# Rescheduling of the fused hybrid layer: input row statistics, last query-norm chain, spill and frame reload, Strassen weight sums, and the opening transposes

A Trainium2 kernel in raw Bass, reviewed for correctness before it was run.

## The reference

~~~python
import jax, jax.numpy as jnp
from jax import lax
import numpy as np
D_MODEL = 2048
BATCH = 1
SEQ = 1024
DEPTH = 1
CHUNK = 64
N_META = 16
D_MIX = D_MODEL
POOL_WIDTH = D_MIX // 2
POOL_WINDOWS = (2, 4, 8, 16)
POOL_GROUP = POOL_WIDTH // len(POOL_WINDOWS)
ATTN_WIDTH = D_MIX - POOL_WIDTH
HEAD_DIM = 64
N_Q_HEADS = ATTN_WIDTH // HEAD_DIM
N_KV_HEADS = max(1, N_Q_HEADS // 8)
GQA_GROUP = N_Q_HEADS // N_KV_HEADS
KV_WIDTH = N_KV_HEADS * HEAD_DIM
WINDOW = 128
WINDOW_CHUNKS = WINDOW // CHUNK
EPS = 1e-6
NEG_INF = -1e30
IN_COLS = 2 * POOL_WIDTH + ATTN_WIDTH + 2 * KV_WIDTH + ATTN_WIDTH
SPLITS = [POOL_WIDTH,
          2 * POOL_WIDTH,
          2 * POOL_WIDTH + ATTN_WIDTH,
          2 * POOL_WIDTH + ATTN_WIDTH + KV_WIDTH,
          2 * POOL_WIDTH + ATTN_WIDTH + 2 * KV_WIDTH]
kernel_name = "hymba_pool_swa_sink_hybrid"
def _rmsnorm(x, g):
    xf = x.astype(jnp.float32)
    y = xf * lax.rsqrt(jnp.mean(xf * xf, axis=-1, keepdims=True) + EPS)
    return (y * g.astype(jnp.float32)).astype(x.dtype)
def _multiscale_pool(v, pool_w, pool_scale):
    b, l, c = v.shape
    vf = v.astype(jnp.float32)
    cs = jnp.cumsum(vf, axis=1)
    t = jnp.arange(l)
    outs = []
    for gi, w in enumerate(POOL_WINDOWS):
        sl = slice(gi * POOL_GROUP, (gi + 1) * POOL_GROUP)
        cg = cs[..., sl]
        lower = jnp.pad(cg, ((0, 0), (w, 0), (0, 0)))[:, :l]
        cnt = jnp.minimum(t + 1, w).astype(jnp.float32)[None, :, None]
        outs.append((cg - lower) / cnt - vf[..., sl])
    d = jnp.stack(outs, axis=2)
    mixed = jnp.einsum('blgc,gcd->blgd', d, pool_w.astype(jnp.float32))
    return (mixed.reshape(b, l, c) * pool_scale.astype(jnp.float32)).astype(v.dtype)
def _gqa_sink_attend(q, k, v, mask, sinks):
    s = jnp.einsum('bcqhgd,bckhd->bchgqk', q.astype(jnp.float32),
                   k.astype(jnp.float32)) * (HEAD_DIM ** -0.5)
    s = jnp.where(mask[None, :, None, None, None, :], s, NEG_INF)
    sink = jnp.broadcast_to(sinks.astype(jnp.float32)[None, None, :, :, None, None],
                            s.shape[:-1] + (1,))
    p = jax.nn.softmax(jnp.concatenate([s, sink], axis=-1), axis=-1)[..., :-1]
    o = jnp.einsum('bchgqk,bckhd->bcqhgd', p, v.astype(jnp.float32))
    return o.astype(q.dtype)
def _attention_branch(q, k, v, q_norm_g, k_norm_g, sinks):
    b, l, _ = q.shape
    s_len = l - N_META
    n_chunks = s_len // CHUNK
    q = _rmsnorm(q.reshape(b, l, N_KV_HEADS, GQA_GROUP, HEAD_DIM), q_norm_g)
    k = _rmsnorm(k.reshape(b, l, N_KV_HEADS, HEAD_DIM), k_norm_g)
    v = v.reshape(b, l, N_KV_HEADS, HEAD_DIM)
    sk = sinks.reshape(N_KV_HEADS, GQA_GROUP)
    o_meta = _gqa_sink_attend(q[:, None, :N_META], k[:, None, :N_META], v[:, None, :N_META],
                              jnp.ones((1, N_META), dtype=bool), sk)
    qc = q[:, N_META:].reshape(b, n_chunks, CHUNK, N_KV_HEADS, GQA_GROUP, HEAD_DIM)
    def band(t):
        meta = jnp.broadcast_to(t[:, None, :N_META], (b, n_chunks, N_META) + t.shape[2:])
        chunks = t[:, N_META:].reshape(b, n_chunks, CHUNK, N_KV_HEADS, HEAD_DIM)
        parts = [meta]
        for off in range(WINDOW_CHUNKS - 1, 0, -1):
            parts.append(jnp.pad(chunks, ((0, 0), (off, 0), (0, 0), (0, 0), (0, 0)))[:, :n_chunks])
        parts.append(chunks)
        return jnp.concatenate(parts, axis=2)
    cidx = jnp.arange(n_chunks)[:, None]
    mask_parts = [jnp.ones((n_chunks, N_META), dtype=bool)]
    for off in range(WINDOW_CHUNKS - 1, 0, -1):
        mask_parts.append(jnp.broadcast_to(cidx >= off, (n_chunks, CHUNK)))
    mask_parts.append(jnp.ones((n_chunks, CHUNK), dtype=bool))
    mask = jnp.concatenate(mask_parts, axis=1)
    o_real = _gqa_sink_attend(qc, band(k), band(v), mask, sk)
    return jnp.concatenate([o_meta.reshape(b, N_META, ATTN_WIDTH),
                            o_real.reshape(b, s_len, ATTN_WIDTH)], axis=1)
def setup_inputs(seed: int = 0) -> dict:
    key = jax.random.key(seed)
    ks = jax.random.split(key, 10)
    f32 = jnp.float32
    x = jax.random.normal(ks[0], (BATCH, SEQ, D_MODEL), f32)
    meta_tokens = jax.random.normal(ks[1], (N_META, D_MODEL), f32)
    norm_g = 1.0 + 0.02 * jax.random.normal(ks[2], (DEPTH, D_MODEL), f32)
    w_in = jax.random.normal(ks[3], (DEPTH, D_MODEL, IN_COLS), f32) * D_MODEL ** -0.5
    pool_w = jax.random.normal(ks[4], (DEPTH, len(POOL_WINDOWS), POOL_GROUP, POOL_GROUP), f32) * POOL_GROUP ** -0.5
    pool_scale = 1.0 + 0.02 * jax.random.normal(ks[5], (DEPTH, POOL_WIDTH), f32)
    q_norm_g = 1.0 + 0.02 * jax.random.normal(ks[6], (DEPTH, HEAD_DIM), f32)
    k_norm_g = 1.0 + 0.02 * jax.random.normal(ks[7], (DEPTH, HEAD_DIM), f32)
    sinks = 0.5 * jax.random.normal(ks[8], (DEPTH, N_Q_HEADS), f32)
    w_out = jax.random.normal(ks[9], (DEPTH, D_MIX, D_MODEL), f32) * D_MIX ** -0.5
    return {"x": x, "meta_tokens": meta_tokens, "norm_g": norm_g, "w_in": w_in,
            "pool_w": pool_w, "pool_scale": pool_scale, "q_norm_g": q_norm_g,
            "k_norm_g": k_norm_g, "sinks": sinks, "w_out": w_out}
def reference(x, meta_tokens, norm_g, w_in, pool_w, pool_scale, q_norm_g, k_norm_g, sinks, w_out):
    b, _, d = x.shape
    meta = jnp.broadcast_to(meta_tokens[None].astype(x.dtype), (b, N_META, d))
    h = jnp.concatenate([meta, x], axis=1)
    for layer in range(DEPTH):
        hn = _rmsnorm(h, norm_g[layer])
        proj = hn @ w_in[layer]
        pv, pg, q, k, v, ag = jnp.split(proj, SPLITS, axis=-1)
        pool_out = _multiscale_pool(pv, pool_w[layer], pool_scale[layer])
        attn_out = _attention_branch(q, k, v, q_norm_g[layer], k_norm_g[layer], sinks[layer])
        mixed = jnp.concatenate([jax.nn.silu(pg) * pool_out,
                                 jax.nn.silu(ag) * attn_out], axis=-1)
        h = h + mixed @ w_out[layer]
    return h[:, N_META:]
_drawn_inputs = setup_inputs
def setup_inputs(seed=0):
    import zlib
    import numpy as np
    out = dict(_drawn_inputs(seed))
    spreads = {}
    factors = {'meta_tokens': 2.816,
     'norm_g': 5.44,
     'pool_scale': 7.857,
     'q_norm_g': 8.0,
     'k_norm_g': 8.0,
     'sinks': 8.0}
    for name, (base, spread) in spreads.items():
        noise = np.random.default_rng([zlib.crc32(name.encode()), seed]).standard_normal(out[name].shape)
        drawn = base * np.exp(spread * noise) if base else spread * noise
        out[name] = __import__('jax').numpy.asarray(drawn.astype(out[name].dtype))
    for name, factor in factors.items():
        out[name] = (out[name] * factor).astype(out[name].dtype)
    return out
~~~

## The kernel before

This version passed the check below.

Parts that the change does not touch are left out, as marked.

~~~python
from contextlib import ExitStack
import concourse.bass as bass
from concourse import mybir
P = 128
D = 2048
KT = D // P
META = 16
SEQ = 1024
HALF = 512
HALVES = SEQ // HALF
COLS = META + HALF
SUB = 272
ROW, META_AT = 576, 48
SPANS = ((slice(0, SUB), slice(SUB, COLS)), (slice(META, COLS),))
SPANS_BY = (0, 2, 3)
CHUNK = 64
NCH = HALF // CHUNK
HD = 64
PAIRS = 8
KVH = 2
GROUPS = 4
QUAD = 4
BAND = META + CHUNK
KEYS = BAND + CHUNK
EPS = 1e-6
MASKED = -1e30
ONE = 1
BLK = 512
TILE_BLKS = 4
RAW = 4
SPLIT = 4
LEAD = 3
KV_BLKS = 2 * TILE_BLKS
Q_BLKS = PAIRS * TILE_BLKS
G_BLKS = 6 * TILE_BLKS
IN_BLKS = KV_BLKS + Q_BLKS + GROUPS * G_BLKS
ROWT = HALF // P
UNITS = 4
FIRST_SPLITS = ({0: (0,), 3: (1, 2), 7: (3, 4), 11: (5, 6), 15: (7,)},
                {3: (3,), 7: (4,), 11: (5, 6), 15: (7,)})
FIRST_LOADS = ((0, 2), (2, 4), (4, 8), (8, 12), (12, 16))
Q4, P1, Q5, P2, Q6, Q7, Q3 = range(7)
HK = KT // 2
PASSES = 2
PASS = 7 * HK
OUT_AT = HALVES * IN_BLKS
OUT_BLKS = PASSES * PASS
# ... lines 48 to 50 left out
C_ID, C_BLK, C_MASK = 0, 128, 256
C_INVW = C_MASK + KEYS
C_EPS = C_INVW + GROUPS
C_N = C_EPS + 1
V_SCALE, V_SINK, V_GQ, V_GK, V_G = 0, 8, 16, 17, 18
V_N = V_G + KT
PAD = 324
def hymba_layer(nc, xcat, norm_g, w_in, w_out, pool_w, vecs, consts, out):
    f32, f32r, bf16 = mybir.dt.float32, mybir.dt.float32r, mybir.dt.bfloat16
    ACT = mybir.ActivationFunctionType
    ALU = mybir.AluOpType
    AX = mybir.AxisListType
    ctx = ExitStack()
    with ctx:
        def sb(name, shape, dt=f32):
            return ctx.enter_context(nc.sbuf_tensor(name, shape, dt))
        def sem(name):
            return ctx.enter_context(nc.semaphore(name))
        mx0 = nc.dram_tensor("mx0", (KT, P, HALF), f32).ap()
        wsum = nc.dram_tensor("wsum", (4, PASSES, D // 2, BLK), f32).ap()
# ... lines 71 to 83 left out
        def sbi(name, shape, dt=f32):
            return inner.enter_context(nc.sbuf_tensor(name, shape, dt))
# ... lines 86 to 168 left out
        R = [ctx.enter_context(nc.psum_tensor(f"R{i}", [P, BLK], f32)) for i in range(3)]
        S = ctx.enter_context(nc.psum_tensor("S", [P, 2, BLK], f32))
        PT = ctx.enter_context(nc.psum_tensor("PT", [P, BLK], f32))
        OP = ctx.enter_context(nc.psum_tensor("OP", [P, 2, BLK], f32))
        O, PM = OP[:, 0, :], OP[:, 1, :]
        KB, VB = ((R[0], R[1]), (PM,)), ((R[2], O), (R[0],))
        PVB = (((R[2], R[0]), (R[1], R[2])), ((R[2],), (R[1],)))
        OV = OP[:, :, :].rearrange("p b (c s n) -> p (b c) s n", c=2, s=2)
        QB = [S[:, 0, :]] + [(R[1][:, :], R[0][:, :], O)[t % 3] for t in range(PAIRS - 1)]
        FB = ([S[:, 0, :], S[:, 1, :], PT[:, :], PM[:, :]], [S[:, 0, :], S[:, 1, :], O])
        YB = ([R[0][:, :], S[:, 0, :], S[:, 1, :], O], [R[1][:, :], R[2][:, :], PT[:, :], PM])
# ... lines 180 to 295 left out
        ME = [ONE + 2 * GROUPS * (h + 1) for h in range(HALVES)]
        OE = [ONE + GROUPS * UNITS * (h + 1) for h in range(HALVES)]
        OUT_UNITS = HALVES * GROUPS * UNITS
# ... lines 299 to 311 left out
        def _(sp):
# ... lines 313 to 321 left out
            def first_block(n, free=True):
                load_block(n, n % RAW, w_in[TILE_BLKS * (n % 2) + n // 2, :, :], free)
            def spill(q):
                sp.wait_ge(s_me, ONE + 2 * (q + 1))
                sp.wait_ge(s_oe, ONE + UNITS * (q + 1))
                for t in (2 * q, HK + 2 * q):
                    sp.dma_start(mx0[t:t + 2, :, :].rearrange("k p c -> p k c"), mixed[:, t:t + 2, :]).then_inc(s_sp, 16)
            def next_frames(q):
                sp.wait_ge(s_sp, 32 * (q + 1))
                if q:
                    sp.wait_ge(s_xc, 32 * q)
                for i in range(2):
                    t, f = HK * i + 2 * q, META + HALF + 2 * P * i
                    sp.dma_start(mixed[:, t:t + 2, :],
                                 xcat[f:f + 2 * P, q * BLK:(q + 1) * BLK].rearrange("(r p) c -> p r c", p=P)).then_inc(s_xc, 16)
            sp.dma_start(cst[:, 0:P], consts[:, 0:P]).then_inc(s_id, 16)
            sp.dma_start(x_meta, xcat[0:META, :]).then_inc(s_xmeta, 16)
# ... lines 339 to 346 left out
            first_frames(3)
            sp.dma_start(cst[:, P:C_N], consts[:, P:C_N]).then_inc(s_cst, 16)
            first_frames(4)
            for h in range(HALVES):
                h0 = h * IN_BLKS
                for n in range(RAW if h == 0 else 0, KV_BLKS):
                    load_block(h0 + n, n % RAW, w_in[TILE_BLKS * (n % 2) + n // 2, :, :])
                if h:
                    spill(GROUPS - 1)
                    for b in range(TILE_BLKS):
                        load_block(h0 + KV_BLKS + b, b % RAW, w_in[KV_BLKS + b, :, :])
                        if b == 1:
                            next_frames(GROUPS - 1)
                with sp.Fori(h, PAIRS) as j:
                    for b in range(TILE_BLKS):
                        n = KV_BLKS + j * TILE_BLKS + b
                        load_block(h0 + n, b % RAW, w_in[n, :, :])
                def group(g):
                    sp.wait_ge(s_pwl, ONE + h * GROUPS + g)
                    sp.dma_start(pw_raw.rearrange("p (a c) -> p a c", a=2),
# ... lines 367 to 377 left out
                else:
                    with sp.Fori(0, GROUPS) as g:
                        group(g)
            def residual(dst, half, r, col, signal):
                sp.dma_start(dst[:, r, :], xcat[META + half * HALF + r * P:META + half * HALF + (r + 1) * P,
                                                col * BLK:(col + 1) * BLK]).then_inc(signal, 16)
            for n in range(OUT_BLKS):
                p, s = divmod(n, PASS)
# ... lines 386 to 423 left out
            for r in range(ROWT):
                sp.wait_ge(s_c12, ROWT + r + 1)
                sp.dma_start(out[P * r:P * (r + 1), D - BLK:], c1[:, r, :]).then_inc(s_last, 16)
            sp.wait_ge(s_last, 16 * ROWT)
        @block.gpsimd
        def _(pool):
            for first in from_one:
                pool.sem_inc(first, ONE)
            pool.memset(kT[:, :], 0.0).then_inc(s_init, 1)
            pool.memset(vT[:, :], 0.0).then_inc(s_init, 1)
            pool.memset(vm[:, :, :].bitcast(f32), 0.0).then_inc(s_init, 1)
            pool.memset(pm[:, :].bitcast(f32), 0.0).then_inc(s_init, 1)
            pool.memset(pnm[:, :, :], 0.0).then_inc(s_init, 1)
            def weight_sums(kind, take, add):
                if add:
                    pool.wait_ge(s_t[kind], 64)
                elif take in (T5, T6):
                    pool.wait_ge(s_t[take], 128)
                for p in range(PASSES):
                    for i in range(2):
                        rows = slice(i * HALF, (i + 1) * HALF)
                        if take in (T5, T6):
                            src = wsum[take, p, rows, :]
                        else:
                            a, b = int(take[1]) - 1, int(take[2]) - 1
                            src = w_out[a * HK * P + i * HALF:a * HK * P + (i + 1) * HALF,
                                        (2 * p + b) * BLK:(2 * p + b + 1) * BLK]
                        if add:
                            pool.dma_start(wsum[kind, p, rows, :], src, accum_op=ALU.add).then_inc(s_t[kind], 16)
                        else:
                            pool.dma_start(wsum[kind, p, rows, :], src).then_inc(s_t[kind], 16)
            WSUMS = ((T5, "B11", False), (T5, "B12", True), (T6, T5, False), (T6, "B22", True),
                     (T4, T6, False), (T4, "B21", True), (T7, "B12", False), (T7, "B22", True))
            chained = 0
            for h in range(HALVES):
                for g in range(GROUPS):
                    for jj in range(2):
                        pool.wait_ge(s_pve, ONE + (h * GROUPS + g) * 2 + jj + 1)
                        pool.wait_ge(s_d, ONE + (h * GROUPS + g) * 2 + jj)
                        if g == 0 and jj == 0:
                            pool.wait_ge(s_rb, (2, 5)[h])
                        if h == 0:
                            pool.tensor_tensor(pv_last[:, g * 2 + jj, :], pv[jj][:, COLS - META:COLS],
                                               rb[:, COLS - META:COLS], ALU.mult).then_inc(s_pvl, 1)
                            pool.wait_ge(s_pvl, g * 2 + jj + 1)
                        scaled = slice(0 if h == 0 else META, COLS)
                        pool.tensor_tensor(pv[jj][:, scaled], pv[jj][:, scaled], rb[:, scaled], ALU.mult).then_inc(s_pvr, 1)
                        pool.wait_ge(s_pvr, ONE + (h * GROUPS + g) * 2 + jj + 1)
                        src = pv[jj]
                        for lev in range(g + 1):
                            dst = psum_w[(g - lev) % 2]
                            step, lo = 2 ** lev, 2 ** (lev + 1) - 1
                            if lev:
                                pool.wait_ge(s_add, chained)
                            ins = pool.tensor_tensor(dst[:, lo:COLS], src[:, lo:COLS],
                                                     src[:, lo - step:COLS - step], ALU.add)
                            if lev < g:
                                ins.then_inc(s_add, 1)
                                chained += 1
                            else:
                                ins.then_inc(s_sum, 1)
                            src = dst
                    weight_sums(*WSUMS[h * GROUPS + g])
            for p in range(PASSES):
                one, two = slice(2 * p * BLK, (2 * p + 1) * BLK), slice((2 * p + 1) * BLK, (2 * p + 2) * BLK)
                for r in range(ROWT):
                    pool.wait_ge(s_c11, p * ROWT + r + 1)
                    pool.dma_start(out[P * r:P * (r + 1), one], c1[:, r, :]).then_inc(s_o11, 16)
                for r in range(ROWT):
                    pool.wait_ge(s_c22, p * ROWT + r + 1)
                    pool.dma_start(out[HALF + P * r:HALF + P * (r + 1), two], c22[:, r, :]).then_inc(s_o22, 16)
                    pool.wait_ge(s_c21, p * ROWT + r + 1)
                    pool.dma_start(out[HALF + P * r:HALF + P * (r + 1), one], c21[:, r, :]).then_inc(s_o21, 16)
                for r in range(ROWT if p == 0 else 0):
                    pool.wait_ge(s_c12, r + 1)
                    pool.dma_start(out[P * r:P * (r + 1), two], c1[:, r, :]).then_inc(s_o12, 16)
            for stored, count in ((s_o11, PASSES), (s_o22, PASSES), (s_o21, PASSES), (s_o12, 1)):
                pool.wait_ge(stored, 16 * ROWT * count)
        @block.scalar
        def _(act):
            def copy(dst, src):
                return nc.scalar.activation(dst, src, ACT.Copy)
            def split_high(n4, off):
                slot = off % RAW
                act.wait_ge(s_raw[slot], 16 * (n4 + off // RAW + 1))
                if not (isinstance(n4, int) and n4 == 0 and off < SPLIT):
                    act.wait_ge(s_blk, ONE + n4 * RAW + (off - SPLIT + 1))
                copy(wh[:, slot, :], raw[:, slot, :]).then_inc(s_wh, 1)
            def first_stats(h, r):
                rows = x_rows(h, r)
                nc.scalar.activation(junk.rearrange("p (k c) -> p k c", c=BLK), rows, ACT.Square,
                                     accum_out=xss[:, r:r + 1]).then_inc(s_xsq, 1)
                act.wait_ge(s_xsq, h * ROWT + r + 1)
                root(P, r)
            def root(rows, col):
                nc.scalar.activation(xsd[0:rows, col:col + 1], xss[0:rows, col:col + 1], ACT.Sqrt,
                                     scale=1.0 / D, bias=eps[0:rows, :]).then_inc(s_xsd, 1)
            def x_high(h, k):
                act.wait_ge(s_xt, x_turn(h, k) + 1)
                if h:
                    act.wait_ge(s_blk, ONE + IN_BLKS - TILE_BLKS + k // 4 + 1)
                nc.scalar.activation(act_cols(k, slice(META, COLS))[0], FB[h][k % len(FB[h])], ACT.Copy,
                                     scale=vec[:, V_G + k:V_G + k + 1]).then_inc(s_xh, 1)
            eps = cst[:, C_EPS:C_EPS + 1]
            act.wait_ge(s_init, 1)
            nc.scalar.activation(junk[:, 0:1], kT[:, 0:1], ACT.Sqrt).then_inc(s_table, 1)
            act.wait_ge(s_table, 1)
            act.wait_ge(s_vec, 16)
            act.wait_ge(s_xg, 1)
            copy(act_cols(slice(0, KT), slice(0, META))[0], meta_g).then_inc(s_xh, 1)
            for h in range(HALVES):
                h4 = h * IN_BLKS // RAW
                for k in range(2 * h, KT):
                    x_high(h, k)
                    for off in FIRST_SPLITS[h].get(k, ()):
                        split_high(h4, off)
                if h == 0:
                    act.wait_ge(s_cst, 16)
                    for i in range(len(FIRST_LOADS)):
                        act.wait_ge(s_xf[i], 16)
                else:
                    act.wait_ge(s_xc, 32 * GROUPS)
                    act.wait_ge(s_gt[3], ONE + GROUPS)
                    act.wait_ge(s_pvr, ONE + 2 * GROUPS)
                first_stats(h, 0)
                first_stats(h, 1)
                if h == 0:
                    act.wait_ge(s_init, 5)
                else:
                    copy(kT[:, 0:CHUNK], kT[:, HALF:HALF + CHUNK]).then_inc(s_kd, 1)
                    copy(vT[:, 0:CHUNK], vT[:, HALF:HALF + CHUNK]).then_inc(s_kd, 1)
                act.wait_ge(s_mix, ONE + h * GROUPS * 2)
                copy(ones_r, cst[:, C_BLK:C_BLK + P]).then_inc(s_ones, 1)
                for s in range(5, KV_BLKS):
                    split_high(h4, s + LEAD)
                    if s < 7:
                        first_stats(h, s - 3)
                if h == 0:
                    act.wait_ge(s_xm, 1)
                    root(META, ROWT)
                else:
                    act.wait_ge(s_me, ME[0])
                    act.wait_ge(s_oe, OE[0])
                def r_columns():
                    act.wait_ge(s_xrs, (2, 3)[h])
                    for r in range(ROWT):
                        copy(r_col[:, r, :], xrs[:, r:r + 1].to_broadcast([P, P])).then_inc(s_rc, 1)
                        nc.scalar.activation(e_col[:, r, :], xsd[:, r:r + 1].to_broadcast([P, P]), ACT.Square,
                                             scale=EPS ** 0.5).then_inc(s_rc, 1)
                    if h == 0:
                        copy(r_meta, xrs[0:META, ROWT:ROWT + 1].to_broadcast([META, P])).then_inc(s_rc, 1)
                        nc.scalar.activation(e_meta, xsd[0:META, ROWT:ROWT + 1].to_broadcast([META, P]), ACT.Square,
                                             scale=EPS ** 0.5).then_inc(s_rc, 1)
                def r_rows():
                    act.wait_ge(s_rt, h + 1)
# ... lines 579 to 584 left out
                def k_square():
                    act.wait_ge(s_blk, ONE + h * IN_BLKS + KV_BLKS - 1)
                    for bank, c in span_banks(h, KB[h]):
                        copy(k_own[:, c], bank).then_inc(s_ke, 1)
                    for bank, c in span_banks(h, KB[h]):
                        for dst in (k_sq, k_sqh):
                            nc.scalar.activation(dst[:, c], bank, ACT.Square).then_inc(s_ksq, 1)
                def k_sqrt():
                    c = slice(SPANS[h][0].start, COLS)
# ... lines 594 to 615 left out
                def q_square(t):
# ... lines 617 to 619 left out
                    for dst in (q_sq[t % 2], q_sqh[t % 2]):
                        nc.scalar.activation(dst, QB[t], ACT.Square).then_inc(s_qsq, 1)
                def q_sqrt(t):
                    if t >= 2:
                        act.wait_ge(s_qn, h * PAIRS + t - 1)
                    act.wait_ge(s_qm, h * PAIRS + t + 1)
                    nc.scalar.activation(q_rs[t % 2], q_rs[t % 2], ACT.Sqrt).then_inc(s_qsd, 1)
                for s in range(Q_BLKS + 1):
                    if s and s % 4 == 0:
# ... lines 629 to 639 left out
                    if s == 10:
                        v_all_out()
                    if s == 18:
                        k_band()
                    if s == 23:
                        v_operand(0)
                q_sqrt(PAIRS - 1)
                act.wait_ge(s_qn, (h + 1) * PAIRS - 1)
                def mix_high(n):
                    p, s = divmod(n, PASS)
                    j, k = divmod(s, HK)
                    if n < 2:
                        act.wait_ge(s_s, ONE + OUT_UNITS)
                    elif n < 4:
                        act.wait_ge(s_o, ONE + OUT_UNITS)
                    else:
                        act.wait_ge(s_blk, ONE + OUT_AT + n - 3)
                    if p == 0:
                        if j == Q4:
                            act.wait_ge(s_oe, OE[1] - (UNITS if k < 6 else 0))
                        elif j in (P1, P2):
                            act.wait_ge(s_a1[k // 2], 16 * (1 + (j == P2)))
# ... lines 662 to 664 left out
                def group(g):
                    G = h * GROUPS + g
                    n0 = KV_BLKS + Q_BLKS + g * G_BLKS
                    n4 = h4 + (KV_BLKS + Q_BLKS) // RAW + g * (G_BLKS // RAW)
                    def qdiag(u):
                        act.wait_ge(s_s, ONE + G * UNITS + u)
                        q = mixed[:, bass.ds(PAIRS + g * 2 + u // 2, 1),
                                  (u % 2) * 256:(u % 2) * 256 + 256].rearrange(
                                      "p a (c t) -> p (a c) t", t=CHUNK)
                        copy(qs[0:HD, :, 0, :], q[0:HD]).then_inc(s_qdh, 1)
                        copy(qs[0:HD, :, 1, :], q[HD:P]).then_inc(s_qdh, 1)
                        copy(qs[HD:P, :, 1, :], q[HD:P]).then_inc(s_qdh, 1)
                    def exps(u):
                        act.wait_ge(s_nm, G * UNITS + u + 1)
# ... lines 679 to 703 left out
                    def pv_out(jj):
# ... lines 705 to 708 left out
                        if h:
                            ins = copy(pv[jj][:, 0:META].unsqueeze(1), pv_last[:, bass.ds(g * 2 + jj, 1), :])
                        ins.then_inc(s_pve, 1)
                    def d_high(jj):
                        act.wait_ge(s_d, ONE + G * 2 + jj + 1)
# ... lines 714 to 734 left out
                    if isinstance(g, int) and g == 3:
                        if h == 0:
                            todo[22].insert(0, (x_high, 1, 0))
                            todo[23].insert(0, (x_high, 1, 1))
                        else:
                            for n, s in enumerate((21, 22, 24)):
                                todo[s].insert(0, (mix_high, n))
                    for s in range(G_BLKS + 1):
                        if s == 12:
                            pv_out(0)
                        elif s == 16:
                            pv_out(1)
                        if s < G_BLKS:
                            split_high(n4, s + LEAD)
                        for f, *a in todo[s]:
                            f(*a)
                with act.Fori(0, 2) as g:
                    group(g)
                act.wait_ge(s_qn, (h + 1) * PAIRS)
                group(2)
                group(3)
            def first_product_out(p, r):
                act.wait_ge(s_blk, ONE + OUT_AT + p * PASS + 2 * HK)
                if p:
                    act.wait_ge(s_qp, ROWT * p)
# ... lines 760 to 770 left out
        def _(dve):
            def sub(dst, a, b):
                return nc.vector.tensor_tensor(dst, a, b, ALU.subtract)
            def split_low(n4, off):
                slot = off % RAW
                dve.wait_ge(s_wh, n4 * RAW + off + 1)
                sub(wl[:, slot, :], raw[:, slot, :], wh[:, slot, :]).then_inc(s_wl, 1)
            def x_low(h, k):
                dve.wait_ge(s_xh, x_turn(h, k) + 1)
# ... lines 780 to 784 left out
            nc.vector.tensor_tensor(meta_g, R[2][:, 0:KT * META].rearrange("p (k c) -> p k c", c=META),
                                    vec[:, V_G:V_G + KT].unsqueeze(2).to_broadcast([P, KT, META]),
                                    ALU.mult).then_inc(s_xg, 1)
            nc.vector.tensor_scalar(gq8[:, :], vec[:, V_GQ:V_GQ + 1], HD ** -0.5, None, ALU.mult).then_inc(s_gq, 1)
            nc.vector.tensor_scalar(hscale[:, :], vec[:, V_SCALE:V_SCALE + PAIRS], 0.5, None, ALU.mult).then_inc(s_gq, 1)
            dve.wait_ge(s_xh, 1)
            meta_h, meta_l = act_cols(slice(0, KT), slice(0, META))
            sub(meta_l, meta_g, meta_h).then_inc(s_xl, 1)
            for h in range(HALVES):
                h4 = h * IN_BLKS // RAW
# ... lines 795 to 799 left out
                if h == 0:
                    nc.vector.tensor_tensor(meta_sq, x_meta, x_meta, ALU.mult).then_inc(s_xmm, 1)
                    dve.wait_ge(s_xmm, 1)
                    nc.vector.tensor_reduce(xss[0:META, ROWT:ROWT + 1], meta_sq, AX.X, ALU.add).then_inc(s_xm, 1)
                    dve.wait_ge(s_gq, 2)
                    dve.wait_ge(s_init, 5)
                for s in range(5, KV_BLKS):
                    split_low(h4, s + LEAD)
                dve.wait_ge(s_xsd, (ROWT + 1, 2 * ROWT + 1)[h])
                nc.vector.reciprocal(xrs[:, 0:ROWT], xsd[:, 0:ROWT]).then_inc(s_xrs, 1)
                if h == 0:
                    nc.vector.reciprocal(xrs[0:META, ROWT:ROWT + 1], xsd[0:META, ROWT:ROWT + 1]).then_inc(s_xrs, 1)
                def k_square_low():
                    for n, c in enumerate(SPANS[h]):
                        dve.wait_ge(s_ksq, 2 * (SPANS_BY[h] + n + 1))
                        sub(k_sql[:, c], k_sq[:, c], k_sqh[:, c]).then_inc(s_ksl, 1)
                def k_mean():
                    dve.wait_ge(s_rb, (4, 6)[h])
                    dve.wait_ge(s_kss, h + 1)
                    for bank, c in span_banks(h, (PT, PM)):
                        nc.vector.scalar_tensor_tensor(k_rs[:, c], bank, 1.0 / HD, r_eps[:, c],
                                                       ALU.mult, ALU.add).then_inc(s_km, 1)
                def v_out():
                    if h:
# ... lines 824 to 838 left out
                        nc.vector.scalar_tensor_tensor(k_meta[:, :], k_own[:, 0:META], gk,
                                                       k_rs[:, 0:META], ALU.mult, ALU.mult)
                    else:
                        dve.wait_ge(s_kd, 1)
                    nc.vector.scalar_tensor_tensor(kT[:, CHUNK:CHUNK + HALF], k_own[:, META:COLS], gk,
                                                   k_rs[:, META:COLS], ALU.mult, ALU.mult).then_inc(s_kn, 1)
                def k_band():
                    for e in range(KVH):
                        src = slice(e * HD, (e + 1) * HD)
                        high = band_h[src, e, :].rearrange("p (c n) -> p c n", n=BAND)
                        dve.wait_ge(s_kbh, 8 * h + (2, 8)[e])
                        for dst in (slice(0, HD), slice(HD, P)):
                            low = band_x[dst, e, :].rearrange("p (c n) -> p c n", n=BAND)
                            sub(low[:, :, 0:CHUNK], kT[src, :].rearrange("p (c n) -> p c n", n=CHUNK),
                                high[:, :, 0:CHUNK])
                            ins = sub(low[:, :, CHUNK:BAND],
                                      k_meta[src, :].unsqueeze(1).to_broadcast([HD, NCH + 1, META]),
                                      high[:, :, CHUNK:BAND])
                    ins.then_inc(s_kbl, 1)
                def v_operand(e):
                    dve.wait_ge(s_vh, 3 * (h * KVH + e + 1))
                    sub(v_s[:, :, 1, :], v_all[:, :, e * HD:(e + 1) * HD], v_s[:, :, 0, :])
                    sub(vm[64:64 + META, 0, :], vm_all[:, e * HD:(e + 1) * HD], vm[0:META, 0, :]).then_inc(s_vl, 1)
                def square_low(t):
                    dve.wait_ge(s_qsq, 2 * (h * PAIRS + t + 1))
                    sub(q_sql[t % 2], q_sq[t % 2], q_sqh[t % 2]).then_inc(s_qsl, 1)
                def q_mean(t):
                    dve.wait_ge(s_qss, h * PAIRS + t + 1)
                    nc.vector.scalar_tensor_tensor(q_rs[t % 2], (PT, PM)[t % 2][:, :], 1.0 / HD, r_eps[:, META:COLS],
                                                   ALU.mult, ALU.add).then_inc(s_qm, 1)
                def q_norm(t):
                    n = h * PAIRS + t
                    dve.wait_ge(s_qsd, n + 1)
# ... lines 872 to 875 left out
                for s in range(Q_BLKS + 1):
# ... lines 877 to 885 left out
                    if s == 4:
                        k_norm()
                    if s > 4 and s % 4 == 1:
                        q_mean(s // 4 - 1)
                    if s > 4 and s % 4 == 2:
                        q_norm(s // 4 - 1)
                    if s == 21:
                        k_band()
                    if s == 25:
                        v_operand(0)
                q_mean(PAIRS - 1)
                q_norm(PAIRS - 1)
                def mix_low(n):
                    p, s = divmod(n, PASS)
                    j, k = divmod(s, HK)
                    dve.wait_ge(s_mh, n + 1)
                    sub(mix_l[n % 4], left_tile(j, k), mix_h[n % 4]).then_inc(s_ml, 1)
                def mix_out(g, jj, bank):
                    G = h * GROUPS + g
                    dve.wait_ge(s_mix, ONE + G * 2 + jj + 1)
                    dve.wait_ge(s_gt[2 + jj], ONE + G + 1)
                    nc.vector.scalar_tensor_tensor(
                        mixed[:, bass.ds(g * 2 + jj, 1), :], bank[:, :].unsqueeze(1),
                        hscale[:, bass.ds(g * 2 + jj, 1)], gate[2 + jj].unsqueeze(1),
                        ALU.mult, ALU.mult).then_inc(s_me, 1)
                def group(g):
                    G = h * GROUPS + g
                    n0 = KV_BLKS + Q_BLKS + g * G_BLKS
                    n4 = h4 + (KV_BLKS + Q_BLKS) // RAW + g * (G_BLKS // RAW)
                    def qdiag(u):
# ... lines 916 to 919 left out
                        sub(qs[HD:P, :, 0, :], q[0:HD], qs[0:HD, :, 0, :])
                        sub(qs[HD:P, :, 1, :], q[HD:P], qs[HD:P, :, 1, :]).then_inc(s_qdl, 1)
                    def row_max(u):
                        dve.wait_ge(s_s, ONE + G * UNITS + u + 1)
# ... lines 924 to 988 left out
                    def pw_low():
                        dve.wait_ge(s_pwh, G + 1)
                        sub(pw_l[:, :], pw_raw, pw_h[:, :]).then_inc(s_pwl, 1)
                    todo = {s: [] for s in range(G_BLKS + 1)}
                    for u in range(UNITS):
# ... lines 994 to 1013 left out
                    if isinstance(g, int) and g == 3:
                        if h == 0:
                            todo[23].insert(0, (x_low, 1, 0))
                            todo[24].insert(0, (x_low, 1, 1))
                        else:
                            for n, s in enumerate((21, 22, 24)):
                                todo[s].insert(0, (mix_low, n))
                    if h == 0 or not (isinstance(g, int) and g == 3):
                        todo[24] += [(mix_out, g, 0, PT), (mix_out, g, 1, R[2])]
                    for s in range(G_BLKS + 1):
                        if s < G_BLKS:
                            split_low(n4, s + LEAD)
                        for f, *a in todo[s]:
                            f(*a)
                with dve.Fori(0, 2) as g:
                    group(g)
                group(2)
                group(3)
            def add(dst, a, b):
                return nc.vector.tensor_tensor(dst, a, b, ALU.add)
            def sum5(k):
                if k == 0:
                    dve.wait_ge(s_blk, ONE + OUT_AT)
                    dve.wait_ge(s_me, ME[1])
                    dve.wait_ge(s_oe, OE[1])
                sub(s5[:, k, :], mixed[:, k, :], mixed[:, HK + k, :]).then_inc(s_s5, 1)
            def sum6(k):
                dve.wait_ge(s_a1[k // 2], 16)
                dve.wait_ge(s_s5, k + 1)
                sub(s6[:, k, :], a1[:, k, :], s5[:, k, :]).then_inc(s_s6, 1)
            def sum7(k):
                dve.wait_ge(s_a1[k // 2], 16)
                dve.wait_ge(s_s5, k + 1)
                sub(mixed[:, k, :], mixed[:, k, :], a1[:, k, :]).then_inc(s_s7, 1)
            def sum3(k):
                dve.wait_ge(s_a1[k // 2], 32)
                dve.wait_ge(s_s6, k + 1)
                sub(s3[:, k, :], a1[:, HK + k, :], s6[:, k, :]).then_inc(s_s3, 1)
            def bank(p, j, r):
                return YB[(7 * p + j) % 2][r]
            def product_out(p, j):
                dve.wait_ge(s_blk, ONE + OUT_AT + p * PASS + (j + 1) * HK)
            def q4_out(p, r):
                product_out(p, Q4)
                dve.wait_ge(s_r21, 16 * ROWT * (p + 1))
                add(c21[:, r, :], bank(p, Q4, r), c21[:, r, :]).then_inc(s_q4, 1)
            def q4_p1(p, r):
                dve.wait_ge(s_q4, p * ROWT + r + 1)
# ... lines 1062 to 1131 left out
        def _(pe):
            mm = nc.tensor.matmul
            def tile(h, n, banks, cols, events=None, slot0=0):
                for b in range(TILE_BLKS):
                    pe.wait_ge(s_wl, ONE + h * IN_BLKS + n + b + 1)
                    for kk in range(4):
# ... lines 1138 to 1148 left out
                        if kk == 3:
                            last.then_inc(s_blk, 1)
                    if events:
                        events(slot0 + b)
# ... lines 1153 to 1158 left out
            last.then_inc(s_xt, 1)
            def first_group(h, k):
                if h == 0:
                    for i, (k0, k1) in enumerate(FIRST_LOADS):
                        if k == k0:
                            pe.wait_ge(s_xf[i], 16)
                else:
                    if k % 4 == 0:
                        pe.wait_ge(s_xc, 32 * (k // 4 + 1))
                    if k == 0:
                        pe.wait_ge(s_ex, ONE + GROUPS * UNITS * (QUAD + 1))
                    elif k == 2:
                        pe.wait_ge(s_oe, OE[0])
                    elif k > 2:
                        pe.wait_ge(s_xl, x_turn(h, k - 3) + 1)
                for r in range(ROWT):
                    last = nc.tensor.transpose(FB[h][k % len(FB[h])][:, r * P:(r + 1) * P], x_tile(h, r, k), ident)
                last.then_inc(s_xt, 1)
            for k in range(4):
                first_group(0, k)
            def first_tiles(h):
                for n in range(KV_BLKS):
                    b, banks = n // 2, (KB, VB)[n % 2][h]
                    pe.wait_ge(s_wl, ONE + h * IN_BLKS + n + 1)
                    if h == 0 and n == 1:
                        pe.wait_ge(s_xg, 1)
                    ahead = len(FB[h])
                    for kk in range(4):
# ... lines 1187 to 1195 left out
                        for bank, c in zip(banks, SPANS[h]):
                            o = bank[:, 0:c.stop - c.start]
                            xh, xl = act_cols(k, c)
                            last = mm(o, wl[:, n % SPLIT, w], xh, start=False, stop=(k == KT - 1))
                        if kk == 3:
                            last.then_inc(s_blk, 1)
                        if n % 2 == 0 and k + ahead < KT:
                            first_group(h, k + ahead)
            for h in range(HALVES):
                if h:
                    first_group(1, 2)
                    pe.wait_ge(s_gv[2], ONE + GROUPS)
                first_tiles(h)
# ... lines 1209 to 1265 left out
                def group(g, e, late):
                    G = h * GROUPS + g
# ... lines 1268 to 1417 left out
def kernel(x, meta_tokens, norm_g, w_in, pool_w, pool_scale, q_norm_g, k_norm_g, sinks, w_out):
# ... lines 1419 to 1422 left out
    vecs = np.concatenate([
        a(pool_scale)[0].reshape(PAIRS, P).T,
        np.repeat(a(sinks)[0].reshape(PAIRS, 2).T, HD, axis=0),
        np.tile(a(q_norm_g)[0], 2)[:, None],
        np.tile(a(k_norm_g)[0], 2)[:, None],
# ... lines 1428 to 1439 left out
    args = [nc.dram_tensor(n, v.shape, mybir.dt.from_np(v.dtype), kind="ExternalInput").ap()
            for n, v in arrays.items()]
    out = nc.dram_tensor("out", (SEQ, D), mybir.dt.float32, kind="ExternalOutput").ap()
# ... lines 1443 to 1446 left out
~~~

## The change

The change smooths the phase boundaries of the layer so that no engine waits in one long block. Row statistics start while the input transposes are still running, and their four square roots become one activation. The last query tile's mean, square root and scaling move into the first slots of group 0. The weight sums are split per pass and spread over the Q phase and the groups. The last spill and reload move ahead of the Q weight loads, and only two `first_group` calls precede the first matmul.

~~~diff
--- before.py
+++ after.py
@@ -37,8 +37,9 @@
 ROWT = HALF // P
 UNITS = 4
 FIRST_SPLITS = ({0: (0,), 3: (1, 2), 7: (3, 4), 11: (5, 6), 15: (7,)},
                 {3: (3,), 7: (4,), 11: (5, 6), 15: (7,)})
+FIRST_STATS = ({11: (0,), 15: (1,)}, {14: (0, 1)})
 FIRST_LOADS = ((0, 2), (2, 4), (4, 8), (8, 12), (12, 16))
 Q4, P1, Q5, P2, Q6, Q7, Q3 = range(7)
 HK = KT // 2
 PASSES = 2
@@ -349,16 +350,14 @@
             first_frames(4)
             for h in range(HALVES):
                 h0 = h * IN_BLKS
                 for n in range(RAW if h == 0 else 0, KV_BLKS):
+                    if h and n == KV_BLKS - 1:
+                        spill(GROUPS - 1)
                     load_block(h0 + n, n % RAW, w_in[TILE_BLKS * (n % 2) + n // 2, :, :])
                 if h:
-                    spill(GROUPS - 1)
-                    for b in range(TILE_BLKS):
-                        load_block(h0 + KV_BLKS + b, b % RAW, w_in[KV_BLKS + b, :, :])
-                        if b == 1:
-                            next_frames(GROUPS - 1)
-                with sp.Fori(h, PAIRS) as j:
+                    next_frames(GROUPS - 1)
+                with sp.Fori(0, PAIRS) as j:
                     for b in range(TILE_BLKS):
                         n = KV_BLKS + j * TILE_BLKS + b
                         load_block(h0 + n, b % RAW, w_in[n, :, :])
                 def group(g):
@@ -433,30 +432,34 @@
             pool.memset(vT[:, :], 0.0).then_inc(s_init, 1)
             pool.memset(vm[:, :, :].bitcast(f32), 0.0).then_inc(s_init, 1)
             pool.memset(pm[:, :].bitcast(f32), 0.0).then_inc(s_init, 1)
             pool.memset(pnm[:, :, :], 0.0).then_inc(s_init, 1)
-            def weight_sums(kind, take, add):
+            WSUMS = ((T5, "B11", False), (T5, "B12", True), (T6, T5, False), (T6, "B22", True),
+                     (T4, T6, False), (T4, "B21", True), (T7, "B12", False), (T7, "B22", True))
+            def weight_sums(place):
+                kind, take, add = WSUMS[place // 2]
+                p = place % 2
                 if add:
                     pool.wait_ge(s_t[kind], 64)
                 elif take in (T5, T6):
                     pool.wait_ge(s_t[take], 128)
-                for p in range(PASSES):
-                    for i in range(2):
-                        rows = slice(i * HALF, (i + 1) * HALF)
-                        if take in (T5, T6):
-                            src = wsum[take, p, rows, :]
-                        else:
-                            a, b = int(take[1]) - 1, int(take[2]) - 1
-                            src = w_out[a * HK * P + i * HALF:a * HK * P + (i + 1) * HALF,
-                                        (2 * p + b) * BLK:(2 * p + b + 1) * BLK]
-                        if add:
-                            pool.dma_start(wsum[kind, p, rows, :], src, accum_op=ALU.add).then_inc(s_t[kind], 16)
-                        else:
-                            pool.dma_start(wsum[kind, p, rows, :], src).then_inc(s_t[kind], 16)
-            WSUMS = ((T5, "B11", False), (T5, "B12", True), (T6, T5, False), (T6, "B22", True),
-                     (T4, T6, False), (T4, "B21", True), (T7, "B12", False), (T7, "B22", True))
+                for i in range(2):
+                    rows = slice(i * HALF, (i + 1) * HALF)
+                    if take in (T5, T6):
+                        src = wsum[take, p, rows, :]
+                    else:
+                        a, b = int(take[1]) - 1, int(take[2]) - 1
+                        src = w_out[a * HK * P + i * HALF:a * HK * P + (i + 1) * HALF,
+                                    (2 * p + b) * BLK:(2 * p + b + 1) * BLK]
+                    if add:
+                        pool.dma_start(wsum[kind, p, rows, :], src, accum_op=ALU.add).then_inc(s_t[kind], 16)
+                    else:
+                        pool.dma_start(wsum[kind, p, rows, :], src).then_inc(s_t[kind], 16)
             chained = 0
             for h in range(HALVES):
+                for i in range(2):
+                    pool.wait_ge(s_blk, ONE + h * IN_BLKS + KV_BLKS + 8 + 12 * i)
+                    weight_sums(8 * h + i)
                 for g in range(GROUPS):
                     for jj in range(2):
                         pool.wait_ge(s_pve, ONE + (h * GROUPS + g) * 2 + jj + 1)
                         pool.wait_ge(s_d, ONE + (h * GROUPS + g) * 2 + jj)
@@ -482,9 +485,10 @@
                                 chained += 1
                             else:
                                 ins.then_inc(s_sum, 1)
                             src = dst
-                    weight_sums(*WSUMS[h * GROUPS + g])
+                        if g < GROUPS - 1:
+                            weight_sums(8 * h + 2 + 2 * g + jj)
             for p in range(PASSES):
                 one, two = slice(2 * p * BLK, (2 * p + 1) * BLK), slice((2 * p + 1) * BLK, (2 * p + 2) * BLK)
                 for r in range(ROWT):
                     pool.wait_ge(s_c11, p * ROWT + r + 1)
@@ -512,13 +516,8 @@
             def first_stats(h, r):
                 rows = x_rows(h, r)
                 nc.scalar.activation(junk.rearrange("p (k c) -> p k c", c=BLK), rows, ACT.Square,
                                      accum_out=xss[:, r:r + 1]).then_inc(s_xsq, 1)
-                act.wait_ge(s_xsq, h * ROWT + r + 1)
-                root(P, r)
-            def root(rows, col):
-                nc.scalar.activation(xsd[0:rows, col:col + 1], xss[0:rows, col:col + 1], ACT.Sqrt,
-                                     scale=1.0 / D, bias=eps[0:rows, :]).then_inc(s_xsd, 1)
             def x_high(h, k):
                 act.wait_ge(s_xt, x_turn(h, k) + 1)
                 if h:
                     act.wait_ge(s_blk, ONE + IN_BLKS - TILE_BLKS + k // 4 + 1)
@@ -536,18 +535,18 @@
                 for k in range(2 * h, KT):
                     x_high(h, k)
                     for off in FIRST_SPLITS[h].get(k, ()):
                         split_high(h4, off)
-                if h == 0:
-                    act.wait_ge(s_cst, 16)
-                    for i in range(len(FIRST_LOADS)):
-                        act.wait_ge(s_xf[i], 16)
-                else:
-                    act.wait_ge(s_xc, 32 * GROUPS)
-                    act.wait_ge(s_gt[3], ONE + GROUPS)
-                    act.wait_ge(s_pvr, ONE + 2 * GROUPS)
-                first_stats(h, 0)
-                first_stats(h, 1)
+                    for r in FIRST_STATS[h].get(k, ()):
+                        if r == 0 and h == 0:
+                            act.wait_ge(s_cst, 16)
+                            for i in range(len(FIRST_LOADS)):
+                                act.wait_ge(s_xf[i], 16)
+                        elif r == 0:
+                            act.wait_ge(s_xc, 32 * GROUPS)
+                            act.wait_ge(s_gt[3], ONE + GROUPS)
+                            act.wait_ge(s_pvr, ONE + 2 * GROUPS)
+                        first_stats(h, r)
                 if h == 0:
                     act.wait_ge(s_init, 5)
                 else:
                     copy(kT[:, 0:CHUNK], kT[:, HALF:HALF + CHUNK]).then_inc(s_kd, 1)
@@ -557,11 +556,15 @@
                 for s in range(5, KV_BLKS):
                     split_high(h4, s + LEAD)
                     if s < 7:
                         first_stats(h, s - 3)
+                act.wait_ge(s_xsq, (h + 1) * ROWT)
+                nc.scalar.activation(xsd[:, 0:ROWT], xss[:, 0:ROWT], ACT.Sqrt,
+                                     scale=1.0 / D, bias=eps).then_inc(s_xsd, 1)
                 if h == 0:
                     act.wait_ge(s_xm, 1)
-                    root(META, ROWT)
+                    nc.scalar.activation(xsd[0:META, ROWT:ROWT + 1], xss[0:META, ROWT:ROWT + 1], ACT.Sqrt,
+                                         scale=1.0 / D, bias=eps[0:META, :]).then_inc(s_xsd, 1)
                 else:
                     act.wait_ge(s_me, ME[0])
                     act.wait_ge(s_oe, OE[0])
                 def r_columns():
@@ -642,9 +645,8 @@
                     if s == 18:
                         k_band()
                     if s == 23:
                         v_operand(0)
-                q_sqrt(PAIRS - 1)
                 act.wait_ge(s_qn, (h + 1) * PAIRS - 1)
                 def mix_high(n):
                     p, s = divmod(n, PASS)
                     j, k = divmod(s, HK)
@@ -737,20 +739,22 @@
                             todo[22].insert(0, (x_high, 1, 0))
                             todo[23].insert(0, (x_high, 1, 1))
                         else:
                             for n, s in enumerate((21, 22, 24)):
-                                todo[s].insert(0, (mix_high, n))
+                                todo[s].append((mix_high, n))
                     for s in range(G_BLKS + 1):
                         if s == 12:
                             pv_out(0)
                         elif s == 16:
                             pv_out(1)
+                        if s == 1 and isinstance(g, int) and g == 0:
+                            q_sqrt(PAIRS - 1)
                         if s < G_BLKS:
                             split_high(n4, s + LEAD)
                         for f, *a in todo[s]:
                             f(*a)
-                with act.Fori(0, 2) as g:
-                    group(g)
+                group(0)
+                group(1)
                 act.wait_ge(s_qn, (h + 1) * PAIRS)
                 group(2)
                 group(3)
             def first_product_out(p, r):
@@ -804,9 +808,9 @@
                     dve.wait_ge(s_gq, 2)
                     dve.wait_ge(s_init, 5)
                 for s in range(5, KV_BLKS):
                     split_low(h4, s + LEAD)
-                dve.wait_ge(s_xsd, (ROWT + 1, 2 * ROWT + 1)[h])
+                dve.wait_ge(s_xsd, (2, 3)[h])
                 nc.vector.reciprocal(xrs[:, 0:ROWT], xsd[:, 0:ROWT]).then_inc(s_xrs, 1)
                 if h == 0:
                     nc.vector.reciprocal(xrs[0:META, ROWT:ROWT + 1], xsd[0:META, ROWT:ROWT + 1]).then_inc(s_xrs, 1)
                 def k_square_low():
@@ -841,21 +845,21 @@
                     else:
                         dve.wait_ge(s_kd, 1)
                     nc.vector.scalar_tensor_tensor(kT[:, CHUNK:CHUNK + HALF], k_own[:, META:COLS], gk,
                                                    k_rs[:, META:COLS], ALU.mult, ALU.mult).then_inc(s_kn, 1)
-                def k_band():
-                    for e in range(KVH):
-                        src = slice(e * HD, (e + 1) * HD)
-                        high = band_h[src, e, :].rearrange("p (c n) -> p c n", n=BAND)
-                        dve.wait_ge(s_kbh, 8 * h + (2, 8)[e])
-                        for dst in (slice(0, HD), slice(HD, P)):
-                            low = band_x[dst, e, :].rearrange("p (c n) -> p c n", n=BAND)
-                            sub(low[:, :, 0:CHUNK], kT[src, :].rearrange("p (c n) -> p c n", n=CHUNK),
-                                high[:, :, 0:CHUNK])
-                            ins = sub(low[:, :, CHUNK:BAND],
-                                      k_meta[src, :].unsqueeze(1).to_broadcast([HD, NCH + 1, META]),
-                                      high[:, :, CHUNK:BAND])
-                    ins.then_inc(s_kbl, 1)
+                def k_band(e):
+                    src = slice(e * HD, (e + 1) * HD)
+                    high = band_h[src, e, :].rearrange("p (c n) -> p c n", n=BAND)
+                    dve.wait_ge(s_kbh, 8 * h + (2, 8)[e])
+                    for dst in (slice(0, HD), slice(HD, P)):
+                        low = band_x[dst, e, :].rearrange("p (c n) -> p c n", n=BAND)
+                        sub(low[:, :, 0:CHUNK], kT[src, :].rearrange("p (c n) -> p c n", n=CHUNK),
+                            high[:, :, 0:CHUNK])
+                        ins = sub(low[:, :, CHUNK:BAND],
+                                  k_meta[src, :].unsqueeze(1).to_broadcast([HD, NCH + 1, META]),
+                                  high[:, :, CHUNK:BAND])
+                    if e == 1:
+                        ins.then_inc(s_kbl, 1)
                 def v_operand(e):
                     dve.wait_ge(s_vh, 3 * (h * KVH + e + 1))
                     sub(v_s[:, :, 1, :], v_all[:, :, e * HD:(e + 1) * HD], v_s[:, :, 0, :])
                     sub(vm[64:64 + META, 0, :], vm_all[:, e * HD:(e + 1) * HD], vm[0:META, 0, :]).then_inc(s_vl, 1)
@@ -888,14 +892,12 @@
                     if s > 4 and s % 4 == 1:
                         q_mean(s // 4 - 1)
                     if s > 4 and s % 4 == 2:
                         q_norm(s // 4 - 1)
-                    if s == 21:
-                        k_band()
+                    if s in (19, 23):
+                        k_band((s - 19) // 4)
                     if s == 25:
                         v_operand(0)
-                q_mean(PAIRS - 1)
-                q_norm(PAIRS - 1)
                 def mix_low(n):
                     p, s = divmod(n, PASS)
                     j, k = divmod(s, HK)
                     dve.wait_ge(s_mh, n + 1)
@@ -1016,18 +1018,22 @@
                             todo[23].insert(0, (x_low, 1, 0))
                             todo[24].insert(0, (x_low, 1, 1))
                         else:
                             for n, s in enumerate((21, 22, 24)):
-                                todo[s].insert(0, (mix_low, n))
+                                todo[s].append((mix_low, n))
                     if h == 0 or not (isinstance(g, int) and g == 3):
                         todo[24] += [(mix_out, g, 0, PT), (mix_out, g, 1, R[2])]
                     for s in range(G_BLKS + 1):
+                        if s == 1 and isinstance(g, int) and g == 0:
+                            q_mean(PAIRS - 1)
                         if s < G_BLKS:
                             split_low(n4, s + LEAD)
                         for f, *a in todo[s]:
                             f(*a)
-                with dve.Fori(0, 2) as g:
-                    group(g)
+                        if s == 1 and isinstance(g, int) and g == 0:
+                            q_norm(PAIRS - 1)
+                group(0)
+                group(1)
                 group(2)
                 group(3)
             def add(dst, a, b):
                 return nc.vector.tensor_tensor(dst, a, b, ALU.add)
@@ -1173,9 +1179,9 @@
                         pe.wait_ge(s_xl, x_turn(h, k - 3) + 1)
                 for r in range(ROWT):
                     last = nc.tensor.transpose(FB[h][k % len(FB[h])][:, r * P:(r + 1) * P], x_tile(h, r, k), ident)
                 last.then_inc(s_xt, 1)
-            for k in range(4):
+            for k in range(2):
                 first_group(0, k)
             def first_tiles(h):
                 for n in range(KV_BLKS):
                     b, banks = n // 2, (KB, VB)[n % 2][h]
@@ -1198,9 +1204,12 @@
                             xh, xl = act_cols(k, c)
                             last = mm(o, wl[:, n % SPLIT, w], xh, start=False, stop=(k == KT - 1))
                         if kk == 3:
                             last.then_inc(s_blk, 1)
-                        if n % 2 == 0 and k + ahead < KT:
+                        if h == 0 and k < 2 and n % 2 == 0:
+                            first_group(h, 2 * k + 2)
+                            first_group(h, 2 * k + 3)
+                        elif n % 2 == 0 and k + ahead < KT:
                             first_group(h, k + ahead)
             for h in range(HALVES):
                 if h:
                     first_group(1, 2)
~~~

## The check

The check is the build for the chip, then a run in the instruction-level simulator with its race detector on. The run must end, and the outputs must be finite and agree with the reference within bounds. The ways it can end:

A. it passes
B. a data race: two accesses to the same memory (SBUF, PSUM or DRAM) that nothing orders, a PSUM bank conflict among them
C. a semaphore race: a wait that different increments can meet, or an increment or clear that is not ordered with a wait and can change what the wait sees
D. deadlock or hang: instructions wait on each other for ever, whether the build finds the cycle, the simulator stops, or the run times out
E. NaN or inf turns up in an output or on the way
F. wrong values: finite, but they differ from the reference by more than the check allows
G. a read of memory that was never written or still holds another tile's data, or an access out of bounds
H. the build refuses the kernel: no space, an operand or instruction that the hardware rules do not allow, or a check of the builder such as low-precision accumulation
I. the chip stops the program with an error

## The review, before the run

**Row statistics (least trusted).**
- `first_stats` lost its `act.wait_ge(s_xsq, h * ROWT + r + 1)`. Each call still writes all of `junk`.
- With `FIRST_STATS[1] = {14: (0, 1)}` two ScalarE instructions write `junk` back to back with no wait between them. In half 0, calls 0 and 1 are separated only by unrelated waits.
- Nothing reads `junk`, and the accumulators go to distinct `xss` columns. What remains is write-after-write on one in-order engine. The Trainium skill's VectorE page documents a same-engine hazard for read-after-write, not for this.
- The old code guards even the table warm-up with `s_table`, so a strict detector could object.
- The true read is guarded. `act.wait_ge(s_xsq, (h + 1) * ROWT)` asks for 4 and 8, and there are exactly four increments per half.
- `s_xsd` now rises by 2 in half 0 and 1 in half 1. That matches `dve.wait_ge(s_xsd, (2, 3)[h])`.
- The half-1 waits on `s_xc`, `s_gt[3]` and `s_pvr` still precede the first use of `junk`. `s_xc` at 128 also implies the spill's `s_me` and `s_oe`.

**Last query chain.**
- VectorE now runs `q_mean(7)`, `split_low(n4, 4)`, `todo[1]`, `q_norm(7)`.
- `split_low` of block 4 needs `split_high`, which needs `s_blk` past block 0 of group 0. This deadlocks only if the PE waits for `s_qn` = 8 before that block.
- `QB[7]` is `R[1]`. If the gate tiles rotate `R[0]`, `R[1]` ahead of `PVB`, the first rewrite of `R[1]` is block 4.
- Before, the `s_wl` wait for block 4 also implied `q_norm(7)`. Now it does not, so an explicit PE wait on `s_qn` is needed. That code is not shown; the author does write explicit `s_qn` waits on ScalarE.
- `q_sqrt(7)` sits before `split_high` in slot 1, and `q_mean(7)` before `split_low`, so that handshake cannot cross.
- ScalarE reaches group 3 only after `s_qn` ≥ (h+1)*8, so tile 7 is ready for `qdiag`.

**Weight sums.**
- Places 0–7 and 8–15 cover 8 entries × 2 passes once each.
- Every copy pair gives 4 × 16 = 64 before an add, and every add pair reaches 128 before `T5` or `T6` is read.
- The second add's wait at 64 was already met before the first add was issued, so its meaning is fixed.
- The `s_blk` gates (KV+8, KV+20) fall inside 32 Q blocks, which need nothing that Pool issues after that half's gates.

**SP order.**
- `spill(3)` before block 7 waits for `s_me` ≥ 9 and `s_oe` ≥ 17. Both come from group 3 of half 0, which needs only the first three blocks of half 1.
- Block 7's raw slot is freed by the split of block 3, after x tile 3.
- `next_frames(3)` therefore lands before the PE needs `s_xc` ≥ 128 at k = 9, earlier than the old order allowed.
- `Fori(0, PAIRS)` covers the four loads formerly written out for half 1.

**Opening transposes.**
- Groups 0 and 1 come first. Then k=0 emits 2 and 3, k=1 emits 4 and 5, and k=2 emits 6, up to k=11 emitting 15. The order and the `s_xt` count are unchanged.
- Tiles 4 and 5 reuse banks 0 and 1 after the matmuls of k=0 and k=1. This is the dependence the old code used for tile 4.
- Block 0's split needs only x tile 0, so the PE's `s_wl` wait closes no cycle.

**Smaller moves.**
- `k_band(0)` at slot 19 and `k_band(1)` at slot 23 keep the `s_kbh` thresholds and one `s_kbl` increment per half, ahead of the groups.
- `mix_high` and `mix_low` move to the end of the same slots on both engines, with the same counts.
- Unrolled groups 0 and 1 take integer g, and the visible `isinstance` tests still select only 0 and 3.
- Numerics are unchanged: the same functions run on the same operands.

The counts close everywhere visible. The open risks are the `junk` overwrite and the unseen ordering on `R[1]`.

A 51%, B 33%, C 3%, D 7%, E 1%, F 2%, G 1%, H 1%, I 1%.
Forecast: A.

## The result

The version failed with a data race.

~~~text
RaceCondition: Single-core race (core 0)
WRITE(row_buf) without proper synchronization with prior op WRITE(row_buf) which is Activation instruction #22, but this WRITE is only synchronized with Activation instructions through #19.
Prior Instruction I-1315 : ACT Activation wait:S[s_xf4]>=16 out=[dt.bfloat16@row_buf_set:[[2112, 128], [1, 2048]], dt.float32@xss_set:[[5, 128], [1, 1]]] in=[dt.float32@mixed_set:[[8192, 128], [1, 2048]], 0, 1, 0] func=ActivationFunctionType.Square  update:S[s_xsq]++1
Current Instruction I-1327 : ACT Activation out=[dt.bfloat16@row_buf_set:[[2112, 128], [1, 2048]], dt.float32@xss_set+1:[[5, 128], [1, 1]]] in=[dt.float32@mixed_set+2048:[[8192, 128], [1, 2048]], 0, 1, 0] func=ActivationFunctionType.Square  update:S[s_xsq]++1
~~~

## The repair

A later version passed the same check. Against the failing version:

~~~diff
--- before.py
+++ after.py
@@ -508,18 +508,20 @@
             def copy(dst, src):
                 return nc.scalar.activation(dst, src, ACT.Copy)
             def split_high(n4, off):
                 slot = off % RAW
                 act.wait_ge(s_raw[slot], 16 * (n4 + off // RAW + 1))
                 if not (isinstance(n4, int) and n4 == 0 and off < SPLIT):
                     act.wait_ge(s_blk, ONE + n4 * RAW + (off - SPLIT + 1))
                 copy(wh[:, slot, :], raw[:, slot, :]).then_inc(s_wh, 1)
             def first_stats(h, r):
+                if h or r:
+                    act.wait_ge(s_xsq, h * ROWT + r)
                 rows = x_rows(h, r)
                 nc.scalar.activation(junk.rearrange("p (k c) -> p k c", c=BLK), rows, ACT.Square,
                                      accum_out=xss[:, r:r + 1]).then_inc(s_xsq, 1)
             def x_high(h, k):
                 act.wait_ge(s_xt, x_turn(h, k) + 1)
                 if h:
                     act.wait_ge(s_blk, ONE + IN_BLKS - TILE_BLKS + k // 4 + 1)
                 nc.scalar.activation(act_cols(k, slice(META, COLS))[0], FB[h][k % len(FB[h])], ACT.Copy,
                                      scale=vec[:, V_G + k:V_G + k + 1]).then_inc(s_xh, 1)
~~~

## Why

**The fault.** Every call of `first_stats` writes its squares to all of `junk` and its row sum to one column of `xss`. The tool's `row_buf` write, 2048 bfloat16 wide beside an `xss` column, is that `junk` output. The old function ended with `act.wait_ge(s_xsq, h * ROWT + r + 1)` and `root(P, r)`. That wait was there for the square root's read of `xss`. It also put each call's completion before whatever ScalarE did next, including the next call's write of `junk`. The change merged the four roots into one activation and deleted the wait with them. The only remaining `s_xsq` wait in the lines shown, `act.wait_ge(s_xsq, (h + 1) * ROWT)`, stands after all four calls.

**The count.** In half 0 the ScalarE activations, counted from 1, run as follows:

- #1 is the table warm-up and #2 the meta copy.
- #3 is x tile 0 and #4 is split 0.
- #5–7 are tiles 1–3 and #8–9 are splits 1 and 2.
- #10–13 are tiles 4–7 and #14–15 are splits 3 and 4.
- #16–19 are tiles 8–11 and #20–21 are splits 5 and 6.
- #22 is `first_stats(0, 0)`, placed at k = 11 by `FIRST_STATS`.
- #23–26 are tiles 12–15 and #27 is split 7.
- #28 is `first_stats(0, 1)`, at k = 15.

The message fits this. The prior write is #22, with `xss_set` and `wait:S[s_xf4]>=16`; the current one writes `xss_set+1`.

"Only synchronized with Activation instructions through #19" also falls out. The call at k = 15 follows `x_high(0, 15)`, which waits on `s_xt` for transpose group 15. The PE issues that group after the k = 11 products (`first_group(h, k + ahead)`, `ahead` = 4). Those products read x tile 11, so they come after `x_high(0, 11)`, which is #19. `split_high(0, 7)` waits for `s_blk` ≥ ONE + 4, which is older work. No wait before #28 depends on #22 or anything later on ScalarE.

**The repair.** It adds `if h or r: act.wait_ge(s_xsq, h * ROWT + r)` at the head of `first_stats`. Call r of half h then starts only when all earlier calls have completed. For h = 1, r = 0 the value is 4, which half 0's final wait already met. For h = 0, r = 0 no earlier call exists, and the warm-up's write of `junk` is covered by `act.wait_ge(s_table, 1)`. This is a real ordering edge between the two writes, not a way round the check. Because it is placed before the write, it still lets other work run between a call and the next one.

**What is unrelated.** The repair is this one hunk, and the version with it passes. So the split weight sums, the earlier spill and frame reload, the moved query chain, the halved `k_band`, the opening transposes and the new `s_xsd` thresholds needed no correction under this check. The single merged `Sqrt` is sound too. Moving the calls into the transpose loop is not the fault in itself: with the wait gone, the old adjacent placement would lack the edge as well (not run).

**Not settled.** The run stopped at the first pair. Calls 1 to 2 and 2 to 3, and the back-to-back pair `{14: (0, 1)}` of half 1, lack a visible edge in the same way, but no run shows them reported. The PE wait that ties k = 11 to tile 11 is in lines left out; the #19 in the message agrees with it.

## On a chip

Probably only the checker objects: both writes go to a scratch output that no line shown reads as data, the sums go to separate `xss` columns, and the later root still waits for all four calls. The Trainium skill's VectorE page measures stale same-engine reads after writes, which the remaining wait covers. Nothing shown says what two overlapping ScalarE writes to the same bytes do, so this rests on the code.

## The review in hindsight

The review named the very spot and ranked it least trusted, then forecast A with B at 33%. The step that went wrong is the discount given at "What remains is write-after-write on one in-order engine", a sentence that is true in itself. Issue order on one engine was allowed to stand in for a wait, and a dead output was taken as a reason for safety. For two ScalarE activations, the detector asks whether a wait or an explicit drain orders their writes of the same bytes, whoever reads them.

The code showed this in two places. The deleted line stood between consecutive `junk` writes in the version that passed. The warm-up, whose output is equally dead, is followed by `act.wait_ge(s_table, 1)` on the same engine. The review quoted that guard and still treated it as a mere possibility.

It also stopped at "separated only by unrelated waits". Following those waits back shows that they reach no further than x tile 11, before call 0, which leaves the suspicion open, not closed.

Its other doubt, the ordering on `R[1]`, was not the cause: the repair leaves it alone and passes. Its counts for `s_xsd`, `s_xsq` and the weight sums agree with that pass.

## What to carry to other kernels

When a wait is deleted because its consumer moved, list every other pair of accesses it ordered, including a scratch output that successive calls overwrite. Under this race detector, two ScalarE activations that write the same bytes were reported for want of a wait between them although no line shown reads the bytes; in-order issue did not count. Trace what the waits in between transitively reach: here they stopped three activations short of the earlier write. Here a wait for the previous call, placed at the head of the next call, restored the edge and left other work free to run between.
